# A change to a kernel

A Trainium2 kernel in raw Bass. Each change is traced through the code before it is run; then its result is given, and at the end why.

## The inputs

From the reference program:

~~~python
D_MODEL = 1024
BATCH = 1
SEQ = 512
DEPTH = 2
GRID_W = 64
Q_BLOCK = 128
N_BRANCHES = 4
BRANCH_WIDTH = 256
A_Q_HEADS = 4
A_KV_HEADS = 2
A_HEAD_DIM = 64
ROPE_THETA = 10000.0
SSM_HEADS = 4
SSM_HEAD_DIM = 64
SSM_GROUPS = 2
SSM_STATE = 128
SSM_CONV = 5
SSM_CHUNK = 128
DIFF_HEADS = 4
DIFF_QK_DIM = 32
DIFF_V_DIM = 64
REL_BUCKETS = 32
REL_MAX_DIST = 128
SGU_GROUPS = 4
SGU_GROUP_DIM = 64
SGU_CHUNK = 128
N_EXPERTS = 16
EC_CAPACITY = 2
D_FF_EXPERT = 1024
PLE_DIM = 256
EPS = 1e-6
IN_SIZES = (
    A_Q_HEADS * A_HEAD_DIM, A_KV_HEADS * A_HEAD_DIM, A_KV_HEADS * A_HEAD_DIM,
    SSM_HEADS * SSM_HEAD_DIM, SSM_HEADS * SSM_HEAD_DIM,
    SSM_GROUPS * SSM_STATE, SSM_GROUPS * SSM_STATE, SSM_HEADS, SSM_HEADS,
    DIFF_HEADS * 2 * DIFF_QK_DIM, DIFF_HEADS * 2 * DIFF_QK_DIM, DIFF_HEADS * DIFF_V_DIM,
    2 * SGU_GROUPS * SGU_GROUP_DIM,
)
IN_WIDTH = sum(IN_SIZES)
CONV_CH = SSM_HEADS * SSM_HEAD_DIM + 2 * SSM_GROUPS * SSM_STATE
HEAD_DIM = 64
BLOCK = 128
def setup_inputs(seed=0):
    out = dict(first_inputs(seed))
    for name, value in second_inputs(seed + 1).items():
        if name != "x":
            out[name + "_2"] = value
    return out
def setup_inputs(seed=0):
    import zlib
    import numpy as np
    out = dict(_drawn_inputs(seed))
    spreads = {}
    factors = {'g_qnorm': 8.0,
     'g_knorm': 8.0,
     'd_skip': 3.976,
     'g_sgu': 2.807,
     'b_spatial': 2.767,
     'g_ple': 4.825,
     'norm_g_2': 8.0,
     'b_ada_2': 6.608,
     'sinks_2': 64.0,
     'w_br_a_2': 2.898,
     'w_br_b_2': 2.775}
    for name, (base, spread) in spreads.items():
        noise = np.random.default_rng([zlib.crc32(name.encode()), seed]).standard_normal(out[name].shape)
        drawn = base * np.exp(spread * noise) if base else spread * noise
        out[name] = __import__('jax').numpy.asarray(drawn.astype(out[name].dtype))
    for name, factor in factors.items():
        out[name] = (out[name] * factor).astype(out[name].dtype)
    return out
~~~

## The kernel

This version passes the check below. Parts that the changes do not touch are left out, as marked.

~~~python
from contextlib import ExitStack
import math
import numpy as np
import concourse.bass as bass
from concourse import mybir
F32 = mybir.dt.float32
F32R = mybir.dt.float32r
ACT = mybir.ActivationFunctionType
ALU = mybir.AluOpType
AX_X = mybir.AxisListType.X
P = 128
S = 512
NT = S // P
D = 1024
# ... lines 15 to 20 left out
Z_Z, Z_XBC, Z_DT = 512, 768, 1536
# ... lines 22 to 42 left out
class Signals:
    def __init__(self, nc, ctx):
        self.banks = [{n: ctx.enter_context(nc.semaphore(f"{n}_{b}")) for n in SIGNALS} for b in range(2)]
# ... lines 46 to 60 left out
def mixer_kernel(nc, a, out):
    with ExitStack() as ctx:
# ... lines 63 to 66 left out
        X = sb("residual", [P, NT, D])
# ... lines 68 to 88 left out
        R = sb("branches", [P, 7680])
        work_at = (nc.sbuf_base + 31) // 32 * 32
        T = sb("work", [P, 6144])
# ... lines 92 to 95 left out
        small = sb("small", [P, 640])
# ... lines 97 to 112 left out
        skew = nc.dram_tensor("skew_scratch", (4, P * 1025), F32, kind="Internal").ap()
        bias_rows = nc.dram_tensor("bias_scratch", (4, 1024), F32, kind="Internal").ap()
# ... lines 115 to 119 left out
        def load_constants():
            s = signals.stage()
            onehot, rel = T[0:32, 0:1024], small[0:32, 0:4]
            rows = T[0:4, 2048:3072].rearrange("p (b n) -> p b n", b=2)
            with nc.Block() as block:
                @block.sync
                def _(e):
# ... lines 127 to 131 left out
                    e.dma_start(bias_rows.rearrange("h (b n) -> h b n", b=2), rows).then_inc(s["stored"], 16)
                    e.wait_ge(s["stored"], 16)
                    e.wait_ge(s["landed_0"], 32)
                @block.tensor
                def _(e):
# ... lines 137 to 140 left out
                def _(e):
                    for c in range(2):
                        e.wait_ge(s["stage_c"], c + 1)
                        e.activation(rows[:, c, :], PS[0:4, c, :], ACT.Copy).then_inc(s["stage_b"], 1)
# ... lines 145 to 166 left out
        def scaled_hi(e, s, n, scale_col):
            for j in range(n):
                e.wait_ge(s["turned"], j + 1)
                e.activation(T_hi[:, j, :], PS[:, j % 4, :], ACT.Copy, scale=scale_col[:, j:j + 1]).then_inc(s["turned_taken_scalar"], 1)
# ... lines 171 to 188 left out
        def norm_stage(loads, scale_col, bias_col=None, experts_of=None, save=False, slabs=None, ple=None):
# ... lines 190 to 192 left out
            with nc.Block() as block:
                @block.sync
                def _(e):
# ... lines 196 to 200 left out
                    if save:
                        e.dma_start(x_saved.rearrange("(t p) d -> p t d", p=P), X[:, :, :]).then_inc(s["stored"], 16)
# ... lines 203 to 210 left out
                    if save:
                        e.wait_ge(s["stored"], 16)
                @block.scalar
                def _(e):
# ... lines 215 to 224 left out
                    for t in range(2, NT):
                        e.activation(U[:, t, :], X[:, t, :], ACT.Copy, scale=rstd[:, t:t + 1]).then_inc(s["scaled_by_scalar"], 1)
# ... lines 227 to 239 left out
                def _(e):
# ... lines 241 to 247 left out
                    e.tensor_scalar(var, ssq, 1.0 / D, EPS, ALU.mult, ALU.add).then_inc(s["var_ready"], 1)
# ... lines 249 to 264 left out
                def _(e):
# ... lines 266 to 293 left out
        x_pad = R[:, 0:6 * 516].rearrange("p (c n) -> p c n", c=6)
        xc = R[:, 4096:7168].rearrange("p (c n) -> p c n", c=6)
        dt_land = R[:, 7168:7232]
# ... lines 297 to 299 left out
        def front_stage(l):
            s = signals.stage()
            Z = z_view(IN1)
            decay = X[:, :, :].rearrange("p t d -> p (t d)").rearrange("p (d t h n) -> p d t h n", d=2, t=NT, h=4)
            xw = R[:, 0:2048].rearrange("p (d t n) -> p d t n", d=2, t=NT)
            prev = R[:, 2048:4096].rearrange("p (d t n) -> p d t n", d=2, t=NT)
            th = T[:, 0:1024].rearrange("p (b n) -> p b n", b=2)
            Y = T[:, 0:1024].rearrange("p (t n) -> p t n", t=NT)
            spread = T[:, 1024:3072].rearrange("p (b h n) -> p b h n", b=4, h=4)
            zs = T[:, 1024:2048].rearrange("p (t n) -> p t n", t=NT)
            off = T[:, 2048:3072].rearrange("p (b n) -> p b n", b=4)
# ... lines 311 to 317 stand in the diff
            dt_row, dtb, alog, ea = small[:, 40:56], small[:, 40:48], small[:, 48:56], small[:, 56:64]
            dtx = small[:, 64:96].rearrange("p (t c) -> p t c", t=NT)
            sp = small[:, 96:128].rearrange("p (t c) -> p t c", t=NT)
            dta = small[:, 160:192].rearrange("p (t c) -> p t c", t=NT)
            delta = small[:, 512:544].rearrange("p (t c) -> p t c", t=NT)
            acs = small[:, 544:576].rearrange("p (d t h) -> p d t h", d=2, t=NT)
            r_last = small[:, 576:608].rearrange("p (d t h) -> p d t h", d=2, t=NT)
# ... lines 325 to 335 stand in the diff
            def by_channel(q):
                return q < 3 or q >= 9
            def first_step(q):
                return 2 * q if q < 3 else 6 + 4 * (q - 3) if q < 9 else 30 + 2 * (q - 9)
# ... lines 340 to 346 left out
                return ap.rearrange("p (h n) -> p h n", h=4)
            def spread_h(ap):
                return ap.unsqueeze(2).to_broadcast([P, 4, 64])
            with nc.Block() as block:
# ... lines 351 to 386 stand in the diff
                    e.dma_start(gate_saved[l, :].rearrange("(p j) -> p j", p=P), ada[:, 16:24]).then_inc(s["stored"], 16)
                    load_late(1)
                    e.wait_ge(s["side_landed"], 64)
                    e.wait_ge(s["stored"], 48)
                @block.tensor
                def _(e):
                    def channels(q, h):
# ... lines 394 to 399 left out
                        for k in range(KD):
                            for m, (w, x) in enumerate(((hi, T_hi), (lo, T_hi), (hi, T_lo))):
                                ins = e.matmul(PS[:, o % 4, :], w[:, k, :], x[:, k, :], start=k == 0 and m == 0, stop=k == KD - 1 and m == 2)
                        ins.then_inc(s["dense_ready"], 1)
                    def tokens(q, t):
# ... lines 405 to 410 left out
                        for k in range(4):
                            for m, (x, w) in enumerate(((T_hi, hi), (T_hi, lo), (T_lo, hi))):
                                ins = e.matmul(PS[:, o % 4, :], x[:, 4 * kh + k, t * P:(t + 1) * P], w[:, k, :], start=kh == 0 and k == 0 and m == 0, stop=kh == 1 and k == 3 and m == 2)
                        ins.then_inc(s["dense_ready"], 1)
                    def steps_of_dt():
                        e.wait_ge(s["lo_ready"], 1)
                        for k in range(KD):
                            for m, (w, x) in enumerate(((dt_hi, T_hi), (dt_lo, T_hi), (dt_hi, T_lo))):
                                ins = e.matmul(PS[0:8, 7, :], w[:, k, :], x[:, k, :], start=k == 0 and m == 0, stop=k == KD - 1 and m == 2)
                        ins.then_inc(s["side_ready"], 1)
                    def turn_dt():
                        e.wait_ge(dt_taken, 1)
                        for t in range(NT):
                            ins = e.transpose(PS[:, 6, t * 8:(t + 1) * 8], dt_T[:, t * P:(t + 1) * P], ident[0:8, 0:8])
# ... lines 425 to 461 left out
                    def outputs(t):
# ... lines 463 to 527 left out
                def _(e):
# ... lines 529 to 535 left out
                    def evict(o):
                        e.wait_ge(s["dense_ready"], step_of_tile(o) + 1)
                        src = PS[:, o % 4, :]
                        t = (o - 6) % 4
                        if o < 6:
                            e.activation(x_pad[:, o, 2:514], src, ACT.Copy).then_inc(s["dense_scalar"], 1)
                        elif o < 10:
                            e.activation(Z[:, t, Z_Z:Z_Z + 256], src[:, 0:256], ACT.Copy, scale=0.5)
                            e.activation(Z[:, t, C_V:C_V + 256], src[:, 256:512], ACT.Copy).then_inc(s["dense_scalar"], 1)
                        elif o < 14:
                            e.activation(Z[:, t, A_QK:A_QK + 512], src, ACT.Copy).then_inc(s["dense_scalar"], 1)
                        elif o < 18:
                            e.activation(Z[:, t, D_UV:D_UV + 512], src, ACT.Copy).then_inc(s["dense_scalar"], 1)
                        else:
                            e.activation(Z[:, o - 18, C_Q:C_Q + 512], src, ACT.Copy).then_inc(s["dense_scalar"], 1)
# ... lines 551 to 555 left out
                    def tanh(c):
# ... lines 557 to 559 left out
                        e.activation(th[:, c % 2, :], xc[:, c, :], ACT.Tanh).then_inc(s["tanh_done"], 1)
# ... lines 561 to 564 left out
                        e.wait_ge(s["gate_done"], t + 1)
                        if t:
                            e.wait_ge(s["squares_ready"], t)
                        e.activation(junk, Y[:, t, :], ACT.Square, accum_out=ssq[:, t:t + 1]).then_inc(s["squares_ready"], 1)
# ... lines 569 to 574 stand in the diff
                    e.activation(dt_T, PS[0:8, 7, :], ACT.Copy).then_inc(dt_taken, 1)
                    evict(0)
                    e.wait_ge(s["stage_a"], 1)
                    e.activation(sp, dtx, ACT.Abs).then_inc(s["scalar_step"], st.add("scalar_step"))
                    e.wait_ge(s[st.name], st.value)
                    e.activation(sp, sp, ACT.Exp, scale=-1.0).then_inc(s["scalar_step"], st.add("scalar_step"))
                    e.wait_ge(s[st.name], st.value)
                    e.activation(sp, sp, ACT.Ln, bias=1.0).then_inc(s["stage_b"], 1)
                    evict(1)
                    evict(2)
# ... lines 585 to 587 left out
                    evict(3)
                    for i in range(4):
                        decay_exp(i)
                    evict(4)
# ... lines 592 to 594 left out
                    evict(5)
# ... lines 596 to 598 left out
                    e.activation(to_end, to_end, ACT.Exp).then_inc(s["exp_done"], 1)
                    e.activation(r_last, r_last, ACT.Exp).then_inc(s["exp_done"], 1)
                    e.activation(acs, acs, ACT.Exp).then_inc(s["exp_done"], 1)
# ... lines 602 to 604 left out
                    evict(6)
                    for t in range(NT):
                        take_tokens(t)
                    evict(7)
                    evict(8)
                    to_hi(6)
                    evict(9)
                    e.wait_ge(s["dense_scalar"], 10)
                    e.activation(zs, Z[:, :, Z_Z:Z_Z + 256], ACT.Tanh).then_inc(s["gate_ready"], 1)
                    to_hi(7)
                    evict(10)
                    evict(11)
                    to_hi(8)
                    evict(12)
                    square(0)
                    evict(13)
                    square(1)
                    to_hi(9)
                    square(2)
                    square(3)
# ... lines 625 to 636 stand in the diff
                    e.memset(x_pad[:, :, 514:516], 0.0).then_inc(s["pool_ready"], 1)
                    for i, (d, t) in enumerate(pairs):
                        v = decay[:, d, t, :, :]
                        e.wait_ge(s["stage_h"], i + 1)
                        e.tensor_tensor(v, v, delta[:, t, 4 * d:4 * d + 4].unsqueeze(2).to_broadcast([P, 4, P]), ALU.mult).then_inc(s["stage_done"], 1)
                        if d:
                            both = decay[:, 0, t, :, :]
                            e.wait_ge(s["stage_done"], i + 1)
                            e.tensor_tensor(both, both, v, ALU.add).then_inc(s["pool_ready"], 1)
                    e.wait_ge(s["xc_ready"], 6)
                    for t in range(NT):
                        e.wait_ge(s["turned_taken_scalar"], t + 1)
                        e.tensor_tensor(h4(Y[:, t, :]), h4(tok[:, t, 0:256]), spread_h(dskip), ALU.mult).then_inc(s["pool_ready"], 1)
                @block.vector
                def _(e):
                    st = Tally()
                    def inner(ins):
                        ins.then_inc(s["vector_step"], st.add("vector_step"))
                    def after_inner():
                        e.wait_ge(s["vector_step"], st.counts["vector_step"])
# ... lines 657 to 665 left out
                    def take_rows(i):
                        d, t = pairs[i]
                        rows = PS[:, 4 + (i + 1) % 4, :].rearrange("p (h n) -> p h n", h=4)
                        last = 0 if d else P - 1
                        e.wait_ge(s["stage_g"], i + 1)
                        inner(e.tensor_copy(r_last[:, d, t, :], rows[:, :, last]))
                        for h in range(4):
                            ins = e.scalar_tensor_tensor(decay[:, d, t, h, :], rows[:, h, :], acs[:, d, t, h:h + 1], neg_ge if d else neg_le, ALU.subtract, ALU.add)
# ... lines 674 to 679 stand in the diff
                            inner(e.tensor_scalar(xc[:, c, :], x_pad[:, c, 0:512], cw[:, c, 0:1], cw[:, c, 5:6], ALU.mult, ALU.add))
                        for k in range(1, 5):
                            for c in (c0, c0 + 1):
# ... lines 683 to 697 left out
                    def use_gram(t):
                        e.wait_ge(s["gram_ready"], t + 1)
                        e.wait_ge(s["pool_ready"], 3 + t)
# ... lines 701 to 706 left out
                    def carry():
                        e.wait_ge(s["product_ready"], 4)
                        for d, order in ((0, (0, 1, 2, 3)), (1, (3, 2, 1, 0))):
                            inner(e.tensor_copy(prev[:, d, order[1], :], PS[:, state_bank[order[0]], d * 256:(d + 1) * 256]))
                            for n in (1, 2):
                                now, nxt = order[n], order[n + 1]
                                after_inner()
                                inner(e.tensor_tensor(h4(tmp), h4(prev[:, d, now, :]), spread_h(r_last[:, d, now, :]), ALU.mult))
                                after_inner()
                                inner(e.tensor_tensor(prev[:, d, nxt, :], tmp, PS[:, state_bank[now], d * 256:(d + 1) * 256], ALU.add))
                            after_inner()
                        e.sem_inc(s["product_taken"], 1)
                    def take_output(t):
# ... lines 720 to 723 left out
                        e.wait_ge(s["pool_ready"], 7 + t)
# ... lines 725 to 728 left out
                        after_inner()
                        e.wait_ge(s["output_taken"], t + 1)
                        for d in parts:
                            inner(e.tensor_tensor(y, y, off[:, 2 * (t % 2) + d, :], ALU.add))
                            after_inner()
                        e.tensor_tensor(y, y, zs[:, t, :], ALU.mult).then_inc(s["gate_done"], 1)
                    e.wait_ge(s["hi_ready"], 1)
                    e.tensor_tensor(dt_lo[:, :, :], dt_land.rearrange("p (k n) -> p k n", k=KD), dt_hi[:, :, :].bitcast(F32), ALU.subtract).then_inc(s["lo_ready"], 1)
                    to_lo(1)
# ... lines 738 to 743 stand in the diff
                    inner(e.scalar_tensor_tensor(delta, dtx, 0.0, sp, ALU.max, ALU.add))
                    after_inner()
                    e.scalar_tensor_tensor(dta, delta, -1.0, ea.unsqueeze(1).to_broadcast([P, NT, 8]), ALU.mult, ALU.mult).then_inc(s["stage_c"], 1)
# ... lines 747 to 749 left out
                    e.wait_ge(s["pool_ready"], 2)
# ... lines 751 to 754 left out
                    after_inner()
# ... lines 756 to 772 left out
                    after_inner()
# ... lines 774 to 778 left out
                    e.wait_ge(s["exp_done"], 3)
                    for d in range(2):
                        inner(e.tensor_tensor(to_end[:, d, :, :], to_end[:, d, :, :], delta[:, :, 4 * d:4 * d + 4], ALU.mult))
                    after_inner()
# ... lines 783 to 786 left out
                    use_gram(1)
                    to_lo(6)
                    use_gram(2)
                    use_gram(3)
# ... lines 791 to 796 stand in the diff
                    for t in range(1, NT):
                        take_output(t)
                    e.wait_ge(s["squares_ready"], NT)
                    e.tensor_scalar(var, ssq, 1.0 / 256, EPS, ALU.mult, ALU.add).then_inc(s["var_ready"], 1)
                    to_lo(9)
                    e.wait_ge(s["root_ready"], 1)
                    inner(e.reciprocal(rstd, root))
# ... lines 804 to 820 stand in the diff
        def embedding_stage(l):
            s = signals.stage()
            sg = T[:, 0:2048].rearrange("p (b n) -> p b n", b=4)
            tmp = T[:, 2048:4096].rearrange("p (b n) -> p b n", b=4)
            with nc.Block() as block:
                @block.sync
                def _(e):
                    signals.zero_other(e)
                    for kh in range(2):
# ... lines 830 to 832 left out
                        if not kh:
                            e.dma_start(ple_side[:, :, :], ple_side_w(l, 1)).then_inc(s["side_landed"], 16)
                @block.tensor
                def _(e):
                    for q in range(2):
                        for kh in range(2):
                            if q or kh:
                                e.wait_ge(s["lo_ready"], 2 * q + kh)
                            for t in range(NT):
                                if q and kh == 0:
                                    e.wait_ge(s["exp_done"], t + 1)
                                exact_products(e, PS[:, t, :], t, kh, kh, 512).then_inc(s["product_ready"], 1)
                            if q and kh == 0:
                                e.wait_ge(s["side_landed"], 16)
# ... lines 847 to 852 left out
                def _(e):
                    def sigmoids(q):
                        for t in range(NT):
# ... lines 856 to 858 left out
                            e.activation(sg[:, t, :], PS[:, t, :], ACT.Sigmoid).then_inc(s["exp_done"], 1)
# ... lines 860 to 869 left out
                def _(e):
# ... lines 871 to 874 left out
                    def add(q):
                        for t in range(NT):
                            d = X[:, t, q * 512:(q + 1) * 512]
                            e.wait_ge(s["exp_done"], NT * q + t + 1)
# ... lines 879 to 909 left out
        def route_stage(l):
# ... lines 911 to 918 left out
            with nc.Block() as block:
                @block.sync
                def _(e):
# ... lines 922 to 926 left out
                def _(e):
# ... lines 928 to 945 left out
                def _(e):
# ... lines 947 to 949 left out
                    e.activation(aff, aff, ACT.Exp).then_inc(s["exp_done"], 1)
# ... lines 951 to 953 left out
                def _(e):
                    e.memset(ones_row, 1.0).then_inc(s["pool_ready"], 1)
                @block.vector
                def _(e):
# ... lines 958 to 966 left out
                    e.wait_ge(s["exp_done"], 1)
# ... lines 968 to 982 left out
                    e.wait_ge(s["pool_ready"], 1)
# ... lines 984 to 993 left out
        def expert_stage(l, gain_col):
# ... lines 995 to 1000 left out
            with nc.Block() as block:
                @block.sync
                def _(e):
# ... lines 1004 to 1018 left out
                def _(e):
# ... lines 1020 to 1026 left out
                    def pair(i2, par, last):
# ... lines 1028 to 1053 left out
                        e.wait_ge(s["pool_ready"], i + 1)
# ... lines 1055 to 1070 left out
                    e.sem_inc(s["stage_h"], 8)
# ... lines 1072 to 1078 left out
                def _(e):
                    with e.Fori(0, n_pairs) as i:
# ... lines 1081 to 1087 left out
                        e.wait_ge(s["pool_ready"], i + 1)
                        e.activation(result_hi[:, :, :], PS[:, 4:6, :], ACT.Copy, scale=slot_weight).then_inc(s["output_taken"], 1)
                @block.vector
                def _(e):
# ... lines 1092 to 1096 left out
                    def pair(i, last):
# ... lines 1098 to 1100 left out
                        ins.then_inc(s["pool_ready"], 1)
# ... lines 1102 to 1126 left out
        def layer2_stage(l):
            s = signals.stage()
            Xf = X[:, :, :].rearrange("p t d -> p (t d)")
# ... lines 1130 to 1148 left out
            side_landed = [s["side_landed_0"], s["side_landed_1"]]
# ... lines 1150 to 1334 left out
            with nc.Block() as block:
                @block.sync
                def _(e):
                    signals.zero_other(e)
                    for q in range(slabs):
                        if q == 3:
                            e.dma_start(sink_row, a["sinks_2"][l, :].partition_broadcast(P)).then_inc(s["inputs_loaded"], 16)
# ... lines 1342 to 1345 left out
                        if 0 <= lag < 12:
                            for g in (2 * lag, 2 * lag + 1):
                                if g >= 2:
                                    e.wait_ge(s["side_ready"], g - 1)
                                e.dma_start(side[:, g % 2, :, :], a["w_sides_2"][l, g, :, :, :]).then_inc(side_landed[g % 2], 16)
                        if q == slabs - 4:
                            e.wait_ge(s["output_taken"], 8)
                            e.dma_start(X[:, :, :], x_saved.rearrange("(t p) d -> p t d", p=P)).then_inc(s["x_loaded"], 16)
                            e.dma_start(row_out, gate_saved[l, :].partition_broadcast(P)).then_inc(s["x_loaded"], 16)
                @block.tensor
                def _(e):
# ... lines 1357 to 1361 left out
                    def dense(i):
# ... lines 1363 to 1404 left out
                        if kind == "gate":
                            g, n = st["g"], st["n"]
                            e.wait_ge(side_landed[g % 2], 16 * (g // 2 + 1))
# ... lines 1408 to 1416 left out
                    def logits(h):
# ... lines 1418 to 1422 left out
                        for kb in (0, 1, 3, 2):
# ... lines 1424 to 1426 left out
                            first = cols(kb, kb).start
# ... lines 1428 to 1447 left out
                    def attend(j):
                        def turn_probs(x):
                            for hh in range(2):
                                u = unit(x, hh)
                                e.wait_ge(s["probs_ready"], u + 1)
# ... lines 1453 to 1501 left out
                def _(e):
# ... lines 1503 to 1510 left out
                    def merged_to_hi(c):
                        e.wait_ge(s["gate_done"], KD + c + 1)
                        e.activation(merged2_hi[:, c, :], merged2[:, c, :], ACT.Copy, scale=0.5).then_inc(s["merged_hi"], 1)
# ... lines 1514 to 1517 left out
                    def evict(i):
                        if i < 0 or i in evicted:
                            return
                        evicted.add(i)
                        st = steps[i]
                        kind, b = st["kind"], i % 2
                        if kind not in ("silu", "gate") and st["by"] != "S":
                            return
                        e.wait_ge(s["dense_ready"], i + 1)
                        if kind == "copy":
                            e.activation(st["dst"], PS[0:st["rows"], b, :], ACT.Copy, scale=st["scale"]).then_inc(s["dense_scalar"], 1)
                        elif kind == "tok":
                            e.activation(st["dst"], PS[:, b, 0:256], ACT.Copy).then_inc(s["dense_scalar"], 1)
                        elif kind == "turn_bv":
                            e.activation(bv, PS[:, b, :].rearrange("p (t n) -> p t n", t=NT), ACT.Copy).then_inc(s["dense_scalar"], 1)
                        elif kind == "silu":
                            if st["before"] is not None:
                                e.wait_ge(s["dense_vector"], st["before"])
                            e.activation(th[:, st["n"] % 2, :], PS[:, b, :], ACT.Tanh, scale=0.5).then_inc(s["dense_scalar"], 1)
                        elif kind == "dots":
                            j, n = st["j"], (st["t"] + 1) * P
                            if j >= 2:
                                e.wait_ge(s["relu_used"], j - 1)
                            e.activation(relu[:, j % 2, 0:n], PS[:, b, 0:n], ACT.Relu).then_inc(s["dense_scalar"], 1)
                        elif kind == "gate":
                            g = st["g"]
                            if 2 <= g < KD + 2:
                                e.wait_ge(s["gate_used"], g - 1)
                            elif g >= KD + 2:
                                e.wait_ge(s["gate_done"], g - 1 - KD)
                            e.activation(sg[:, g % 2, :], PS[:, b, :], ACT.Tanh, scale=0.5).then_inc(s["dense_scalar"], 1)
                            if g > 16:
                                merged_to_hi(g - 17)
                            if g == 23:
                                merged_to_hi(7)
                    def front(h):
# ... lines 1554 to 1563 left out
                        e.activation(v, v, ACT.Exp, scale=-1.0).then_inc(s["scalar_step"], st_.add("scalar_step"))
# ... lines 1565 to 1569 left out
                    def attend(j):
                        def exps(x):
# ... lines 1572 to 1575 left out
                            for hh in range(2):
# ... lines 1577 to 1580 left out
                                e.activation(Pr[:, u % 4, 0:n], Sl[:, u % 4, 0:n], ACT.Exp, bias=nmax[:, u:u + 1], accum_out=rsum[:, u:u + 1]).then_inc(s["exp_done"], 1)
# ... lines 1582 to 1608 left out
                def _(e):
# ... lines 1610 to 1617 left out
                    def inner(ins):
                        ins.then_inc(s["vector_step"], st_.add("vector_step"))
# ... lines 1620 to 1623 left out
                    def evict(i):
# ... lines 1625 to 1633 left out
                        if kind == "copy":
                            if st["scale"] == 1.0:
                                e.tensor_copy(st["dst"], PS[0:st["rows"], b, :]).then_inc(s["dense_vector"], 1)
                            else:
                                e.tensor_scalar(st["dst"], PS[0:st["rows"], b, :], st["scale"], None, ALU.mult).then_inc(s["dense_vector"], 1)
# ... lines 1639 to 1660 left out
                        elif kind == "turn_iw":
                            e.tensor_scalar(small[:, 8:24], PS[:, b, 0:16], 4 ** -0.5 * 64 ** -0.5, None, ALU.mult).then_inc(s["dense_vector"], 1)
# ... lines 1663 to 1713 left out
                    def attend(j):
# ... lines 1715 to 1719 left out
                        def normalize(x):
# ... lines 1721 to 1723 left out
                            e.wait_ge(s["exp_done"], u + 2)
# ... lines 1725 to 1732 left out
                            for hh in range(2):
                                e.tensor_scalar(Pr[:, (u + hh) % 4, 0:n], Pr[:, (u + hh) % 4, 0:n], rinv[:, u + hh:u + hh + 1], None, ALU.mult).then_inc(s["probs_ready"], 1)
                        def maxima(x):
# ... lines 1736 to 1742 left out
                            for hh in range(2):
                                e.wait_ge(s["logits_ready"], u + hh + 1)
                                if x >= 2:
                                    e.wait_ge(s["exp_done"], u + hh - 3)
# ... lines 1747 to 1763 left out
                    def pick(r):
                        t, first = rounds[r]
# ... lines 1766 to 1797 left out
        def late_stage(l):
            s = signals.stage()
            Z = z_view(IN1)
# ... lines 1801 to 1818 left out
            side_landed = [s["side_landed_0"], s["side_landed_1"]]
# ... lines 1820 to 1910 left out
            with nc.Block() as block:
                @block.sync
                def _(e):
                    signals.zero_other(e)
                    def load_side(q):
                        n, c = branch_of[q // 4], q % 4
                        e.dma_start(side[:, q % 2, :, :], a["w_branch"][l, n, :, c * 256:(c + 1) * 256].rearrange("(k p) n -> p k n", p=P)).then_inc(side_landed[q % 2], 16)
                    def load_slab(q):
                        e.dma_start(ring_land[:, q % 3, :], late_slab(l, q)).then_inc(landed[q % 3], 16)
                    e.dma_start(qk_gain, a["g_qk"][l, :].partition_broadcast(P).rearrange("p (h d) -> p h d", h=6)).then_inc(s["inputs_loaded"], 16)
                    e.dma_start(rope, a["c_rope"].rearrange("c (t p) n -> p c t n", p=P)).then_inc(s["inputs_loaded"], 16)
                    load_side(0)
                    e.dma_start(ws, a["w_spatial"][l, :, :, :].rearrange("g t n -> t g n")).then_inc(s["stored"], 16)
                    e.dma_start(bs, a["b_spatial"][l, :, :]).then_inc(s["stored"], 16)
                    e.dma_start(sgu_gain, a["g_sgu"][l, :].partition_broadcast(P)).then_inc(s["stored"], 16)
                    e.dma_start(lam_v, a["lambdas"][l, :].partition_broadcast(P).rearrange("p (i n) -> p i n", i=4)).then_inc(s["stored"], 16)
                    e.dma_start(lam_init, a["c_lam"][l, :].partition_broadcast(P)).then_inc(s["stored"], 16)
                    e.dma_start(diff_gain, a["g_diff"][l, :].partition_broadcast(P)).then_inc(s["stored"], 16)
                    load_side(1)
                    for h in range(4):
                        src = skew[h:h + 1, 0:P * 1024].rearrange("a (p c) -> (a p) c", p=P)[:, 127:127 + 896]
                        e.dma_start(bias_tiles[:, h, :], src).then_inc(s["side_landed"], 16)
# ... lines 1933 to 1942 left out
                def _(e):
# ... lines 1944 to 1948 left out
                    def dense(i):
# ... lines 1950 to 1976 left out
                        if kind == "gate":
                            g, n, q = st["g"], st["n"], st["slab"]
                            e.wait_ge(side_landed[q % 2], 16 * (q // 2 + 1))
# ... lines 1980 to 1990 left out
                    def attend(j):
                        def turn_probs(x):
                            if x < 8:
                                for hh in range(2):
                                    u = 2 * x + hh
                                    e.wait_ge(s["probs_ready"], u + 1)
# ... lines 1997 to 2002 left out
                            e.wait_ge(s["probs_ready"], per_unit(x))
# ... lines 2004 to 2024 left out
                        def logits(x):
# ... lines 2026 to 2030 left out
                            if 0 < x <= 8:
                                e.wait_ge(s["exp_done"], 2 * x)
# ... lines 2033 to 2049 left out
                def _(e):
# ... lines 2051 to 2058 left out
                    def merged_to_hi(c):
                        e.wait_ge(s["merged_sum"], c + 1)
                        e.activation(merged_hi[:, c, :], sums[:, c, :], ACT.Copy, scale=0.5).then_inc(s["merged_hi"], 1)
                    def evict(i):
                        if i < 0 or i in evicted:
                            return
                        evicted.add(i)
                        st = steps[i]
                        if st["by"] != "S":
                            return
                        e.wait_ge(s["dense_ready"], i + 1)
                        if st["kind"] == "turn":
                            e.activation(st["dst"], PS[:, i % 2, :], ACT.Copy).then_inc(s["dense_scalar"], 1)
                        else:
                            g = st["g"]
                            if g >= 2:
                                e.wait_ge(s["gate_done"], g - 1)
                            e.activation(sg[:, g % 2, :], PS[:, i % 2, :], ACT.Tanh, scale=0.5).then_inc(s["dense_scalar"], 1)
                            if g > 24:
                                merged_to_hi(g - 25)
                            if g == 31:
                                merged_to_hi(7)
# ... lines 2081 to 2142 left out
                def _(e):
                    st_ = Tally()
                    evicted, last = set(), -1
                    def inner(ins):
                        ins.then_inc(s["vector_step"], st_.add("vector_step"))
                    def after_inner():
                        e.wait_ge(s[st_.name], st_.value)
# ... lines 2150 to 2155 left out
                    def evict(i):
                        if i < 0 or i in evicted:
                            return
                        evicted.add(i)
                        st = steps[i]
                        kind, b = st["kind"], i % 2
                        if kind == "gate":
                            g, c = st["g"], st["c"]
                            v = sg[:, g % 2, :]
                            e.wait_ge(s["dense_scalar"], st["taken"][1])
                            e.wait_ge(s["side_ready"], g + 1)
                            if g < KD:
                                e.scalar_tensor_tensor(sums[:, c, :], v, 1.0, PS[:, 7, :], ALU.add, ALU.mult).then_inc(s["gate_used"], 1)
                                e.wait_ge(s["gate_used"], g + 1)
                                e.sem_inc(s["gate_done"], 1)
                                return
                            e.scalar_tensor_tensor(v, v, 1.0, PS[:, 7, :], ALU.add, ALU.mult).then_inc(s["gate_used"], 1)
                            if g > 24:
                                merged_to_lo(g - 25)
                            e.wait_ge(s["gate_used"], g + 1)
                            e.tensor_tensor(sums[:, c, :], sums[:, c, :], v, ALU.add).then_inc(s["gate_done"], 1)
                            if g >= 24:
                                e.wait_ge(s["gate_done"], g + 1)
                                e.sem_inc(s["merged_sum"], 1)
                            if g == 31:
                                merged_to_lo(7)
                            return
                        if st["by"] != "V":
                            return
                        e.wait_ge(s["dense_ready"], i + 1)
                        if kind == "turn":
                            e.tensor_copy(st["dst"], PS[:, b, :]).then_inc(s["dense_vector"], 1)
                        elif kind == "spatial":
                            g = st["g"]
                            u = Z[:, :, D_UV + g * 64:D_UV + (g + 1) * 64]
                            e.scalar_tensor_tensor(u, PS[:, b, 0:256].rearrange("p (t n) -> p t n", t=NT), bs[:, g:g + 1], u, ALU.add, ALU.mult).then_inc(s["dense_vector"], 1)
                        else:
                            d = X[:, st["t"], (st["i"] // 4) * 256:(st["i"] // 4 + 1) * 256]
                            if st["i"] == 0:
                                e.wait_ge(s["x_loaded"], 16)
                            e.tensor_tensor(d, d, PS[:, b, 0:256], ALU.add).then_inc(s["dense_vector"], 1)
# ... lines 2197 to 2217 left out
                                    e.tensor_scalar(Pr[:, (u + hh) % 4, :], Pr[:, (u + hh) % 4, :], rinv[:, u + hh:u + hh + 1], None, ALU.mult).then_inc(s["probs_ready"], 1)
# ... lines 2219 to 2222 left out
                            e.scalar_tensor_tensor(Pr[:, u % 4, :], Pr[:, u % 4 + 1, :], extra[:, one], Pr[:, u % 4, :], ALU.mult, ALU.add).then_inc(s["probs_ready"], 1)
# ... lines 2224 to 2340 left out
        def row_norm_stage(gain_name, store):
# ... lines 2342 to 2345 left out
            with nc.Block() as block:
                @block.sync
                def _(e):
# ... lines 2349 to 2359 left out
                def _(e):
# ... lines 2361 to 2368 left out
                def _(e):
# ... lines 2370 to 2378 left out
        def clear_stage():
            s = signals.stage()
            with nc.Block() as block:
                @block.sync
                def _(e):
# ... lines 2384 to 2409 left out
def shape_constants():
# ... lines 2411 to 2424 left out
    rows, cols = np.floor(pos / 64), pos % 64
# ... lines 2426 to 2441 left out
def kernel(**inputs):
# ... lines 2443 to 2453 left out
    b_ada = laid["b_ada_2"]
# ... lines 2455 to 2505 left out
~~~

## The check

Each version is built for the chip and then run in the instruction-level simulator with its race detector on. The run must end, and the outputs must be finite and agree with the reference within bounds. A version can fail by a data race, a semaphore race, a deadlock, NaN or inf, wrong values, a read of memory that it has not written, or a refusal by the build. The simulator fills memory that was never written with NaN and refuses most reads of bytes that still belong to an earlier tile.

## Change 1, to the kernel above

~~~diff
--- before.py
+++ after.py
@@ -311,7 +311,7 @@
             ssm_row, dskip, gain = T[:, 3072:3332], T[:, 3072:3076], T[:, 3076:3332]
             junk, tmp = T[:, 3332:3588], T[:, 3588:3844]
             tok = T[:, 4096:6144].rearrange("p (t n) -> p t n", t=NT)
-            dt_T = Z[0:8, 0, Z_XBC:Z_XBC + 512]
+            dt_T = T[0:8, 3332:3844]
             dt_taken = s["relu_used"]
             cwb = small[:, 0:36]
             cw = cwb.rearrange("p (c k) -> p c k", c=6)
@@ -325,11 +325,21 @@
             to_end = small[:, 608:640].rearrange("p (d t h) -> p d t h", d=2, t=NT)
             ssq, var, root, rstd = (small[:, 8 * i + 328:8 * i + 332] for i in range(4))
             Xf = X[:, :, :].rearrange("p t d -> p (t d)")
-            places = [R[:, D * n:D * (n + 1)] for n in range(6)] + [Xf[:, D * n:D * (n + 1)] for n in range(4)]
-            c_row, c_tanh = T[:, 4096:5120], T[:, 5120:6144]
-            ada, b_ada, g_ada = small[:, 352:376], small[:, 376:400], small[:, 400:408]
+            rows = [Z[:, n, 1024:2048] for n in range(3)]
+            X_of, R_of = (lambda n: Xf[:, D * n:D * (n + 1)]), (lambda n: R[:, D * n:D * (n + 1)])
+            places_a = rows + [T[:, 5120:6144]]
+            places_b = rows + [X_of(n) for n in (2, 3)]
+            places_c = rows + [R_of(n) for n in range(5)]
+            places_d = [R_of(n) for n in (5, 6)] + [X_of(n) for n in range(4)] + [T[:, 5120:6144]]
+            c_row, c_tanh = Z[:, 3, 1024:2048], T[:, 4096:5120]
+            c_ready = s["probs_ready"]
+            ada, b_ada, g_ada = small[:, 360:384], small[:, 384:408], small[:, 408:416]
             ada_landed = [s["landed_0"], s["landed_1"]]
-            ada_groups = [(g, range(5 * g, min(5 * g + 5, 24))) for g in range(5)]
+            ada_groups = [(0, places_a, ada_landed[0], 64), (4, places_b, ada_landed[1], 80), (9, places_c, ada_landed[0], 192), (17, places_d, ada_landed[1], 192)]
+            def load_ada(e, g, places):
+                first, group, sem, _ = ada_groups[g]
+                for n in places:
+                    e.dma_start(group[n], a["w_ada_T"][l, first + n, :, :]).then_inc(sem, 16)
             landed = [s["slab_landed_0"], s["slab_landed_1"], s["slab_landed_2"]]
             pairs = [(d, t) for d in range(2) for t in range(NT)]
             state_bank = (6, 7, 4, 5)
@@ -351,36 +361,37 @@
                 @block.sync
                 def _(e):
                     signals.zero_other(e)
+                    e.dma_start(c_row, a["c_2"][0, :].partition_broadcast(P)).then_inc(s["stored"], 16)
                     e.dma_start(cwb, a["conv_wb"][l, :, :]).then_inc(s["inputs_loaded"], 16)
                     e.dma_start(dt_row, a["dt_row"][l, :].partition_broadcast(P)).then_inc(s["inputs_loaded"], 16)
                     e.dma_start(ssm_row, a["ssm_row"][l, :].partition_broadcast(P)).then_inc(s["inputs_loaded"], 16)
                     e.dma_start(b_ada, a["b_ada_2"][l, :, :]).then_inc(s["inputs_loaded"], 16)
                     e.dma_start(g_ada, a["norm_g_2"][l, :, :]).then_inc(s["inputs_loaded"], 16)
-                    for h in range(4):
-                        e.dma_start(skew[h:h + 1, :].rearrange("a (p c) -> (a p) c", p=P)[:, 0:1024], bias_rows[h, :].partition_broadcast(P)).then_inc(s["side_landed"], 16)
+                    load_ada(e, 0, range(4))
                     def load_slab(q):
                         e.wait_ge(s["dense_ready"], last_step(q - 3) + 1)
                         e.dma_start(ring_land[:, q % 3, :], a["w_front"][l, q, :, :]).then_inc(landed[q % 3], 16)
-                    def load_ada(g, outputs):
-                        for j in outputs:
-                            e.dma_start(places[5 * (g % 2) + j - 5 * g], a["w_ada_T"][l, j, :, :]).then_inc(ada_landed[g % 2], 16)
                     def load_late(q):
                         e.wait_ge(s["dense_ready"], last_step(8 + (q + 1) % 3) + 1)
                         e.dma_start(ring_land[:, q, :], late_slab(l, q)).then_inc(slot_loaded[3 + q], 16)
-                    for q in range(3, 10):
+                    load_slab(3)
+                    e.wait_ge(s["merged_sum"], 1)
+                    load_ada(e, 1, range(3))
+                    for h in range(4):
+                        e.dma_start(skew[h:h + 1, :].rearrange("a (p c) -> (a p) c", p=P)[:, 0:1024], bias_rows[h, :].partition_broadcast(P)).then_inc(s["side_landed"], 16)
+                    for q in range(4, 9):
                         load_slab(q)
+                    e.wait_ge(s["pool_ready"], 6)
+                    load_ada(e, 1, range(3, 5))
+                    load_slab(9)
+                    e.wait_ge(s["merged_sum"], 2)
+                    load_ada(e, 2, range(3))
                     e.wait_ge(s["output_ready"], NT)
-                    e.dma_start(c_row, a["c_2"][0, :].partition_broadcast(P)).then_inc(s["stored"], 16)
-                    load_ada(*ada_groups[0])
+                    load_ada(e, 2, range(3, 8))
                     load_slab(10)
-                    load_ada(*ada_groups[1])
-                    e.wait_ge(s["merged_sum"], 1)
-                    load_ada(*ada_groups[2])
+                    e.wait_ge(s["pool_ready"], 10)
+                    load_ada(e, 3, range(7))
                     load_late(2)
-                    e.wait_ge(s["merged_sum"], 2)
-                    load_ada(*ada_groups[3])
-                    e.wait_ge(s["merged_sum"], 3)
-                    load_ada(*ada_groups[4])
                     load_late(0)
                     e.wait_ge(s["merged_ready"], 1)
                     e.dma_start(modulation_saved[l, :, :], ada[:, 0:16]).then_inc(s["stored"], 16)
@@ -569,6 +580,8 @@
                     e.activation(dt_hi[:, :, :], dt_land.rearrange("p (k n) -> p k n", k=KD), ACT.Copy).then_inc(s["hi_ready"], 1)
                     to_hi(1)
                     to_hi(2)
+                    e.wait_ge(s["stored"], 16)
+                    e.activation(c_tanh, c_row, ACT.Tanh, scale=0.5).then_inc(c_ready, 1)
                     e.wait_ge(s["inputs_loaded"], 80)
                     e.activation(ea, alog, ACT.Exp).then_inc(s["scalar_step"], st.add("scalar_step"))
                     e.wait_ge(s["side_ready"], 1)
@@ -625,12 +638,13 @@
                     e.wait_ge(s["var_ready"], 1)
                     e.activation(root, var, ACT.Sqrt).then_inc(s["root_ready"], 1)
                     to_hi(10)
-                    evict(14)
-                    evict(15)
-                    e.wait_ge(s["stored"], 16)
-                    e.activation(c_tanh, c_row, ACT.Tanh, scale=0.5).then_inc(s["exp_done"], 1)
-                    for o in range(16, 22):
+                    for o in range(14, 18):
                         evict(o)
+                    e.wait_ge(s["merged_sum"], 3)
+                    for o in range(18, 21):
+                        evict(o)
+                    e.wait_ge(s["merged_sum"], 4)
+                    evict(21)
                 @block.gpsimd
                 def _(e):
                     e.memset(x_pad[:, :, 0:2], 0.0).then_inc(s["pool_ready"], 1)
@@ -674,6 +688,13 @@
                             if h < 3:
                                 inner(ins)
                         ins.then_inc(s["stage_f"], 1)
+                    def ada_sums(g):
+                        first, group, sem, landed_by = ada_groups[g]
+                        e.wait_ge(sem, landed_by)
+                        for n, v in enumerate(group):
+                            inner(e.tensor_tensor_reduce(v, v, c_row, 0.5, 0.0, ALU.mult, ALU.add, ada[:, first + n:first + n + 1]))
+                        after_inner()
+                        e.sem_inc(s["merged_sum"], 1)
                     def conv(c0):
                         e.wait_ge(s["dense_scalar"], c0 + 2)
                         for c in (c0, c0 + 1):
@@ -738,6 +759,10 @@
                     to_lo(2)
                     e.wait_ge(s["inputs_loaded"], 80)
                     inner(e.tensor_scalar(cwb, cwb, 0.5, None, ALU.mult))
+                    e.wait_ge(c_ready, 1)
+                    inner(e.scalar_tensor_tensor(c_row, c_tanh, 1.0, c_row, ALU.add, ALU.mult))
+                    after_inner()
+                    ada_sums(0)
                     e.wait_ge(s["side_ready"], 2)
                     e.tensor_tensor(dtx, PS[:, 6, 0:32].rearrange("p (t c) -> p t c", t=NT), dtb.unsqueeze(1).to_broadcast([P, NT, 8]), ALU.add).then_inc(s["stage_a"], 1)
                     e.wait_ge(s["stage_b"], 1)
@@ -791,6 +816,7 @@
                     e.wait_ge(s["gate_ready"], 1)
                     inner(e.scalar_tensor_tensor(zs, zs, 1.0, Z[:, :, Z_Z:Z_Z + 256], ALU.add, ALU.mult))
                     to_lo(7)
+                    ada_sums(1)
                     carry()
                     take_output(0)
                     to_lo(8)
@@ -804,17 +830,9 @@
                     after_inner()
                     for t in range(NT):
                         inner(e.scalar_tensor_tensor(Z[:, t, Z_XBC:Z_XBC + 256], Y[:, t, :], rstd[:, t:t + 1], gain, ALU.mult, ALU.mult))
+                    ada_sums(2)
                     to_lo(10)
-                    e.wait_ge(s["exp_done"], 4)
-                    inner(e.scalar_tensor_tensor(c_row, c_tanh, 1.0, c_row, ALU.add, ALU.mult))
-                    after_inner()
-                    for g, outputs in ada_groups:
-                        e.wait_ge(ada_landed[g % 2], 16 * (5 * (g // 2) + len(outputs)))
-                        for j in outputs:
-                            v = places[5 * (g % 2) + j - 5 * g]
-                            inner(e.tensor_tensor_reduce(v, v, c_row, 0.5, 0.0, ALU.mult, ALU.add, ada[:, j:j + 1]))
-                        after_inner()
-                        e.sem_inc(s["merged_sum"], 1)
+                    ada_sums(3)
                     inner(e.tensor_tensor(ada, ada, b_ada, ALU.add))
                     after_inner()
                     e.scalar_tensor_tensor(ada[:, 8:16], ada[:, 8:16], 1.0, g_ada, ALU.add, ALU.mult).then_inc(s["merged_ready"], 1)
~~~

### Trace

1. Hunks in order.
 - dt_T moves from Z row 0 to `T[0:8, 3332:3844]`.
 - Ada place lists: `rows` = Z rows 0-2, columns 1024:2048; c_row is Z row 3; c_tanh is T 4096:5120. ada, b_ada and g_ada shift to small 360:416. c_ready is probs_ready. There are four groups, with a new load_ada.
 - Sync queue: c_row load first, group 0 at once, groups 1-3 interleaved with slabs, skew writes moved later.
 - Scalar: tanh of c moves early; evict(18) to evict(20) wait merged_sum 3, evict(21) waits 4.
 - Vector: ada_sums helper, called for groups 0, 1, 2 and 3; old loop removed.

2. Do the group numbers cover 24 columns and match the waits? Sizes are 4, 5, 8 and 7. Firsts 0, 4, 9, 17 plus sizes end at 4, 9, 17, 24. On landed_0: 4*16 = 64, then 64+8*16 = 192. On landed_1: 5*16 = 80, then 80+7*16 = 192. Every wait asks for the full total of what was issued, which fits the Trainium skill's DMA page: only the full count means all data landed. Group 2 increments landed_0 only after `e.wait_ge(s["merged_sum"], 2)`, so after the vector wait for 64 passed. Group 3 follows on the same queue, after the wait for 80. No mixed increments.

3. Semaphore `stored`: c_row gives 16, scalar waits 16. The next two increments follow merged_ready, which depends on c_ready, so they come after that wait; the final wait for 48 matches three DMAs. exp_done loses its fourth increment together with `e.wait_ge(s["exp_done"], 4)`; printed waits ask for at most 3. probs_ready has no other printed use in this stage.

4. c_row: DMA, scalar tanh after 16, then vector after c_ready writes c_row in place. The scalar read precedes c_ready, so both hazards are ordered. after_inner follows before ada_sums(0). The formula c*(1+tanh(c/2)) with factor 0.5 in the reduce is unchanged.

5. T 4096:6144 is tok. Can take_tokens write it while group 0 uses T 5120:6144 or c_tanh? ada_sums(0) ends with after_inner; then the vector issues dtx with stage_a. Scalar waits stage_a before its sp chain, and take_tokens comes after evict(6), later. Closed. Group 3 reloads T 5120:6144, which is tok for t=2,3. Its gpsimd readers finish at pool_ready: 2 memsets, 4 sums, 4 Y products = 10, and sync waits 10. Tensor readers precede output_ready 4, on the same queue earlier. Closed.

6. dt_T now shares bytes with junk and tmp. Scalar writes it after side_ready 1, tensor transposes it, and the vector waits side_ready 2 before dtx. tmp is written in carry, later on the vector queue; junk is written by square(0), after gate_done. Both follow the transpose. ssm_row ends at 3332, so no overlap. Partitions 0:8 keep the same base.

7. X_of(2), X_of(3) are X 2048:4096, decay with d=1. Sync waits pool_ready 6. For i = 4 (t=0): `both` add gives 3; for i = 7, it gives 6. Each add reads v of d=1 and writes d=0; all reads end there. Does anything read d=1 later? use_gram waits 3+t, which fits the d=0 sum; its body is left out. Group 3 reloads X_of(2..3) after merged_sum 2, so after ada_sums(1).

8. R: places_c covers R 0:5120 and places_d R 5120:7168. Both are loaded after output_ready 4, when xw, prev and xc are done with. dt_land starts at 7168 and stays untouched. Groups c and d share no bytes, so group 3 loading before ada_sums(2) ends is harmless.

9. Z rows. Group 1 loads rows after merged_sum 1, group 2 after merged_sum 2. Writers of Z: Z_Z at 512:768, Z_XBC 768:1024 by the vector, and C_V, A_QK, D_UV, C_Q. Suspicion: does one evicted before tile 18 land in 1024:2048? Offsets are left out. From IN_SIZES the running sums are A 0, z 512, xbc 768, dt 1536 (matching the three printed constants), then C_Q 1544, C_V 2056, D_UV 2312. Under that layout only C_Q, tiles 18-21, meets the rows. Tiles 18-20 wait merged_sum 3, after the last use of rows; tile 21 wipes c_row only after merged_sum 4. The old dt_T at columns 768:1280 would have met row 0, which explains hunk 1.

10. small: rstd is 352:356, so the old ada at 352 would now collide, because sums begin early. New 360:384, 384:408 and 408:416 are disjoint from it and from delta at 512. A hidden owner of 408:416 is not printed.

11. Deadlock. Sync blocks on merged_sum 1 after load_slab(3). The vector needs c_ready (scalar after to_hi(2), slabs already ahead) and 64, issued at the start; reached. Slabs 4-8 need steps of slabs 1-5, with evicts 0-9 ahead of to_hi(8). pool_ready 6 rests on decay work placed before evict(6). merged_sum 2 needs to_lo(7) and 80, both issued before. output_ready 4 needs carry and take_output, not slab 10. load_slab(10) waits slab 7's steps.

12. The end: to_hi(10) stands before evict(14), and slab 8's steps need only evicts 10-13. Evict(18) waits ada_sums(2), which needs root_ready (before to_hi(10)) and 192 on landed_0, sent. Evict(21) waits ada_sums(3), which needs to_lo(10) and group 3, whose issue needs slab 7 done and pool_ready 10. load_late(2) and load_late(0) come after group 3 in the queue and hold nothing back. Tile 20 needs evict(16) and tile 21 needs evict(17), both before the new waits. No cycle.

13. Skew writes only move; side_landed still totals 64 before the final wait. tensor_tensor_reduce keeps its form, and ada columns are all summed before the ada + b_ada add, with after_inner between.

14. Weighing: no fault is met on the printed lines. The riskiest new access is the DMA into Z rows that tiles 18-21 later overwrite, closed by the merged_sum 3 and 4 waits; the remaining doubt is the hidden Z offsets and small 408:416. The forecast is a pass.

Verdict before the run: it passes the check (chance of passing: 77 in 100).

### Result

The version passed the check. It also gave the right result on a Trainium2 chip.

## Why change 1 passed

A near version failed with a data race:

~~~text
RaceCondition: Single-core race (core 0)
WRITE(work) without proper synchronization with prior op READ(work) which is Pool instruction #22, but this WRITE is only synchronized with Pool instructions through #21. The current op is SDMA packets on HWDGE queue of SP (qSPDynamicHW) engines 0,1,2,3,4,5,6,7,8,9,10,11,12,13,14,15 (#52 on engine 0).
Prior Instruction I-1412 :  PL TensorTensor wait:S[turned_taken_scalar_1]>=3 out=[dt.float32@work_set+512:[[6144, 128], [1, 256]]] in=[dt.float32@work_set+5120:[[6144, 128], [1, 256]], dt.float32@work_set+3072:[[6144, 128], [1, 4], [0, 64]]] op=AluOpType.mult  update:S[pool_ready_1]++1
[cut]
~~~

From that version to this one:

~~~diff
--- before.py
+++ after.py
@@ -334,5 +334,5 @@
             c_row, c_tanh = Z[:, 3, 1024:2048], T[:, 4096:5120]
             c_ready = s["probs_ready"]
-            ada, b_ada, g_ada = small[:, 352:376], small[:, 376:400], small[:, 400:408]
+            ada, b_ada, g_ada = small[:, 360:384], small[:, 384:408], small[:, 408:416]
             ada_landed = [s["landed_0"], s["landed_1"]]
             ada_groups = [(0, places_a, ada_landed[0], 64), (4, places_b, ada_landed[1], 80), (9, places_c, ada_landed[0], 192), (17, places_d, ada_landed[1], 192)]
@@ -390,4 +390,5 @@
                     load_ada(e, 2, range(3, 8))
                     load_slab(10)
+                    e.wait_ge(s["pool_ready"], 10)
                     load_ada(e, 3, range(7))
                     load_late(2)
~~~

The easiest place to break is the last entry of `places_d`, `T[:, 5120:6144]`. Those bytes are also `tok` for t = 2 and 3, which Pool reads in `h4(tok[:, t, 0:256])`. In this version `e.wait_ge(s["pool_ready"], 10)` stands before `load_ada(e, 3, range(7))`. The count comes from the code: two memsets, four `both` sums and four Y products make 10, so the reload follows the last Pool read.

The near version lacks that wait. It also kept `ada` at `small[:, 352:376]`, over `rstd` at 352:356, a separate fault that the message does not report. Its message names the pair: Pool instruction #22 (I-1412) reads work+5120, waits `turned_taken_scalar_1` >= 3, and is therefore the t = 2 product. The later SP DMA write is ordered only through #21, the t = 1 product. So the earlier `e.wait_ge(s["output_ready"], NT)` on the same queue did not cover #22; why it reached just #21 lies in left-out lines. The t = 3 read of the same region stood likewise uncovered by the printed waits, though no message shows it.

The rule comes from the message and the code: a DMA that overwrites bytes must be ordered after every earlier reader, and a wait on another engine's progress covers only what that progress depended on.

The trace in hindsight. Step 5 decided it: it recounted 2 + 4 + 4 = 10 and tied the sync wait to the `tok` readers, exactly the pair in the near version's message. Step 14 ranked the Z rows as riskiest, while the near run broke at the `tok` bytes that step 5 had closed. Steps 7, 9 and 10 leaned on the unseen gram body, Z offsets derived from `IN_SIZES`, and an unseen owner of small 408:416; steps 5, 8 and 11 also took the order of tensor readers and of `output_ready` from left-out lines. The pass settles these doubts for the checker, and the chip run gave right results.

To carry over. When a DMA prefetch is moved into a buffer that several engines still read, list the readers per engine and check that the issuing queue's waits cover the last read of each, directly or through progress that depended on it. Here a wait on `output_ready` left a Pool read of `tok` uncovered until the `pool_ready` count of 10 was added.
